# Norm-weight broadcast through the tensor engine, a second scratch tile for the K statistics, and the split of the mixed activations pulled into a peeled last round

A Trainium2 kernel in raw Bass, reviewed for correctness before it was run.

## The reference

~~~python
import math
import jax, jax.numpy as jnp
from jax import lax
import numpy as np
D_MODEL = 2048
BATCH = 1
SEQ = 512
DEPTH = 1
MIX_WIDTH = D_MODEL
ATTN_WIDTH = MIX_WIDTH // 2
POOL_WIDTH = MIX_WIDTH - ATTN_WIDTH
HEAD_DIM = 64
N_ATTN_HEADS = ATTN_WIDTH // (2 * HEAD_DIM)
ROT_DIM = HEAD_DIM // 4
ROPE_THETA = 500000.0
POOL_WINDOWS = (2, 4, 8, 16)
N_POOL_GROUPS = len(POOL_WINDOWS)
POOL_GROUP = POOL_WIDTH // N_POOL_GROUPS
IN_WIDTH = 4 * ATTN_WIDTH + 2 * POOL_WIDTH
Q_BLOCK = 128
EPS = 1e-6
kernel_name = 'hybrid_diffattn_pool_block'
def lambda_init(layer_idx):
    return 0.8 - 0.6 * math.exp(-0.3 * (layer_idx - 1))
def rms_norm(x, w):
    xf = x.astype(jnp.float32)
    y = xf * lax.rsqrt(jnp.mean(xf * xf, axis=-1, keepdims=True) + EPS)
    return (y * w.astype(jnp.float32)).astype(x.dtype)
def rope_partial(t, cos, sin):
    half = ROT_DIM // 2
    tf = t.astype(jnp.float32)
    t1 = tf[..., :half]
    t2 = tf[..., half:ROT_DIM]
    out = jnp.concatenate([t1 * cos - t2 * sin, t2 * cos + t1 * sin, tf[..., ROT_DIM:]], axis=-1)
    return out.astype(t.dtype)
def diff_attention(q, k, v, q_norm_w, k_norm_w, lq1, lk1, lq2, lk2, subln_w, lam_init):
    B, S, _ = q.shape
    H, d = N_ATTN_HEADS, HEAD_DIM
    q = rms_norm(q.reshape(B, S, H, 2, d), q_norm_w)
    k = rms_norm(k.reshape(B, S, H, 2, d), k_norm_w)
    pos = jnp.arange(S, dtype=jnp.float32)
    inv_freq = ROPE_THETA ** (-jnp.arange(0, ROT_DIM, 2, dtype=jnp.float32) / ROT_DIM)
    ang = pos[:, None] * inv_freq[None, :]
    cos = jnp.cos(ang)[None, :, None, None, :]
    sin = jnp.sin(ang)[None, :, None, None, :]
    q = rope_partial(q, cos, sin)
    k = rope_partial(k, cos, sin)
    vh = v.reshape(B, S, H, 2 * d).transpose(0, 2, 1, 3)
    kt = k.transpose(0, 2, 3, 1, 4)
    nb = S // Q_BLOCK
    qb = q.reshape(B, nb, Q_BLOCK, H, 2, d).transpose(1, 0, 3, 4, 2, 5)
    f32 = jnp.float32
    lam = (jnp.exp(jnp.sum(lq1.astype(f32) * lk1.astype(f32)))
           - jnp.exp(jnp.sum(lq2.astype(f32) * lk2.astype(f32))) + lam_init)
    scale = 1.0 / math.sqrt(d)
    def block(qblk):
        s = jnp.einsum('bhcqd,bhckd->bhcqk', qblk, kt).astype(f32) * scale
        p = jax.nn.softmax(s, axis=-1)
        a = p[:, :, 0] - lam * p[:, :, 1]
        return jnp.einsum('bhqk,bhke->bhqe', a.astype(vh.dtype), vh)
    o = lax.map(block, qb)
    o = o.transpose(1, 0, 3, 2, 4).reshape(B, S, H, 2 * d)
    o = rms_norm(o, subln_w) * (1.0 - lam_init)
    return o.reshape(B, S, ATTN_WIDTH)
def centred_mean(u, w):
    B, S, C = u.shape
    lo = w // 2
    hi = w - 1 - lo
    up = jnp.pad(u.astype(jnp.float32), ((0, 0), (lo + 1, hi), (0, 0)))
    c = lax.cumsum(up, axis=1)
    total = c[:, w:w + S] - c[:, :S]
    pos = jnp.arange(S)
    cnt = (jnp.minimum(pos + hi, S - 1) - jnp.maximum(pos - lo, 0) + 1).astype(jnp.float32)
    return total / cnt[None, :, None]
def multiscale_pool(u, w_pool, pool_scale):
    B, S, _ = u.shape
    ug = u.reshape(B, S, N_POOL_GROUPS, POOL_GROUP)
    diffs = [centred_mean(ug[:, :, g], w) - ug[:, :, g].astype(jnp.float32)
             for g, w in enumerate(POOL_WINDOWS)]
    dg = jnp.stack(diffs, axis=2).astype(u.dtype)
    y = jnp.einsum('bsgc,gcd->bsgd', dg, w_pool).reshape(B, S, POOL_WIDTH)
    return y * pool_scale
def setup_inputs(seed: int = 0) -> dict:
    key = jax.random.key(seed)
    ks = jax.random.split(key, 14)
    nrm = jax.random.normal
    f32 = jnp.float32
    x = nrm(ks[0], (BATCH, SEQ, D_MODEL), f32)
    norm_w = 1.0 + 0.02 * nrm(ks[1], (DEPTH, D_MODEL), f32)
    w_in = nrm(ks[2], (DEPTH, D_MODEL, IN_WIDTH), f32) * D_MODEL ** -0.5
    q_norm_w = 1.0 + 0.02 * nrm(ks[3], (DEPTH, HEAD_DIM), f32)
    k_norm_w = 1.0 + 0.02 * nrm(ks[4], (DEPTH, HEAD_DIM), f32)
    lambda_q1 = 0.1 * nrm(ks[5], (DEPTH, HEAD_DIM), f32)
    lambda_k1 = 0.1 * nrm(ks[6], (DEPTH, HEAD_DIM), f32)
    lambda_q2 = 0.1 * nrm(ks[7], (DEPTH, HEAD_DIM), f32)
    lambda_k2 = 0.1 * nrm(ks[8], (DEPTH, HEAD_DIM), f32)
    subln_w = 1.0 + 0.02 * nrm(ks[9], (DEPTH, 2 * HEAD_DIM), f32)
    w_pool = nrm(ks[10], (DEPTH, N_POOL_GROUPS, POOL_GROUP, POOL_GROUP), f32) * POOL_GROUP ** -0.5
    pool_scale = 1.0 + 0.02 * nrm(ks[11], (DEPTH, POOL_WIDTH), f32)
    w_out = nrm(ks[12], (DEPTH, MIX_WIDTH, D_MODEL), f32) * MIX_WIDTH ** -0.5
    return {'x': x, 'norm_w': norm_w, 'w_in': w_in, 'q_norm_w': q_norm_w, 'k_norm_w': k_norm_w,
            'lambda_q1': lambda_q1, 'lambda_k1': lambda_k1, 'lambda_q2': lambda_q2, 'lambda_k2': lambda_k2,
            'subln_w': subln_w, 'w_pool': w_pool, 'pool_scale': pool_scale, 'w_out': w_out}
def reference(x, norm_w, w_in, q_norm_w, k_norm_w, lambda_q1, lambda_k1, lambda_q2, lambda_k2,
              subln_w, w_pool, pool_scale, w_out):
    A, P = ATTN_WIDTH, POOL_WIDTH
    for l in range(DEPTH):
        h = rms_norm(x, norm_w[l])
        proj = h @ w_in[l]
        q, k, v, g_a, u_p, g_p = jnp.split(proj, [A, 2 * A, 3 * A, 4 * A, 4 * A + P], axis=-1)
        attn = diff_attention(q, k, v, q_norm_w[l], k_norm_w[l], lambda_q1[l], lambda_k1[l],
                              lambda_q2[l], lambda_k2[l], subln_w[l], lambda_init(l + 1))
        pool = multiscale_pool(u_p, w_pool[l], pool_scale[l])
        mixed = jnp.concatenate([attn * jax.nn.silu(g_a), pool * jax.nn.silu(g_p)], axis=-1)
        x = x + mixed @ w_out[l]
    return x
_drawn_inputs = setup_inputs
def setup_inputs(seed=0):
    import zlib
    import numpy as np
    out = dict(_drawn_inputs(seed))
    spreads = {}
    factors = {'norm_w': 3.41,
     'q_norm_w': 7.305,
     'k_norm_w': 8.0,
     'lambda_q1': 8.0,
     'lambda_q2': 3.2,
     'lambda_k2': 4.922,
     'subln_w': 8.0,
     'pool_scale': 8.0}
    for name, (base, spread) in spreads.items():
        noise = np.random.default_rng([zlib.crc32(name.encode()), seed]).standard_normal(out[name].shape)
        drawn = base * np.exp(spread * noise) if base else spread * noise
        out[name] = __import__('jax').numpy.asarray(drawn.astype(out[name].dtype))
    for name, factor in factors.items():
        out[name] = (out[name] * factor).astype(out[name].dtype)
    return out
~~~

## The kernel before

This version passed the check below.

Parts that the change does not touch are left out, as marked.

~~~python
import math
from contextlib import ExitStack
import concourse.bass as bass
from concourse import mybir
F32 = mybir.dt.float32
F32R = mybir.dt.float32r
ALU = mybir.AluOpType
ACT = mybir.ActivationFunctionType
AX_X = mybir.AxisListType.X
P = 128
HEAD_DIM = 64
N_WINDOWS = 4
EPS = 1e-6
LAMBDA_INIT = 0.2
PAD = 8
RAW_SLOTS = 4
W_SLOTS = 4
def hybrid_block(nc, x, norm_w, w_in, q_norm_w, k_norm_w, lq1, lk1, lq2, lk2, subln_w, w_pool,
                 pool_scale, w_out, identity, pair_ones, rope_cos, rope_sin, inv_count, out):
    SEQ, D = x.shape
    KT = D // P
    ST = SEQ // P
    A = w_in.shape[1] // 6
    GC = 256
    ROUNDS = A // GC
    UNITS, HALVES = 24, 48
    G_UNITS, G_HALVES = 4, 8
    IN_HALVES = ROUNDS * HALVES
    NC = 512
    CHUNKS = D // NC
    C_UNITS, C_HALVES = KT // 2, KT
    START = 1
    CREDIT = ST + START
    ITEMS = 2 * ST
    SCALE = 1.0 / math.sqrt(HEAD_DIM)
    XW = SEQ + 2 * PAD
    Q, K, V, GA, U, GP = range(6)
    with ExitStack() as ctx:
        def sb(name, shape, dt=F32):
            return ctx.enter_context(nc.sbuf_tensor(name, shape, dt))
        def sem(name):
            return ctx.enter_context(nc.semaphore(name))
# ... lines 43 to 66 left out
        cos_t = sb("cos_t", [P, SEQ])
        sin_t = sb("sin_t", [P, SEQ])
        ident = sb("ident", [P, P])
        ones_pair = sb("ones_pair", [P, P])
        ones_pair_r = sb("ones_pair_r", [P, P], F32R)
        ones_all_r = sb("ones_all_r", [P, P], F32R)
        qw = sb("qw", [P, 1])
        kw = sb("kw", [P, 1])
        sw = sb("sw", [P, 1])
        eps_t = sb("eps_t", [P, 1])
        p_scale = sb("p_scale", [P, 2])
        lam_in = sb("lam_in", [P, 4, HEAD_DIM])
        lam_prod = sb("lam_prod", [P, 2, HEAD_DIM])
        lam_sum = sb("lam_sum", [P, 2])
        lam_exp = sb("lam_exp", [P, 2])
        neg_lam = sb("neg_lam", [P, 1])
        x_ss = sb("x_ss", [P, ST])
        x_rms = sb("x_rms", [P, ST])
        x_rstd = sb("x_rstd", [P, ST])
# ... lines 86 to 90 left out
        ps = ctx.enter_context(nc.psum_tensor("ps", [P, 8, 512], F32))
        S0, TB, OB = 4, 6, 7
        OUT_BANKS = ((0, 1, TB, OB), (2, 3, S0, S0 + 1))
        x_rows = mixed[:, :].rearrange("p (t n) -> p t n", t=ST)
        norm_row = work[:, 0:D]
        def wk(i):
            return work[:, i * 2 * XW:(i + 1) * 2 * XW].rearrange("p (c n) -> p c n", c=2)[:, :, PAD:PAD + SEQ]
        def wk_cols(i, a, b):
            return work[:, i * 2 * XW:(i + 1) * 2 * XW].rearrange("p (c n) -> p c n", c=2)[:, :, a:b]
        def twice(t):
            return t[:, :].unsqueeze(1).to_broadcast([P, 2, SEQ])
        const_in = sem("const_in")
        lam_loaded = sem("lam_loaded")
        norm_row_in = sem("norm_row_in")
        x_in = [sem(f"x_in{i}") for i in range(ST)]
        ident_in, q_moved, k_moved = sem("ident_in"), sem("q_moved"), sem("k_moved")
        q_low_ready, squares_low_ready = sem("q_low_ready"), sem("squares_low_ready")
        x_squared, x_rms_ready, x_normed = sem("x_squared"), sem("x_rms_ready"), sem("x_normed")
        x_transposed, h_hi_ready, h_lo_ready = sem("x_transposed"), sem("h_hi_ready"), sem("h_lo_ready")
        setup_step, lam_summed, lam_exped = sem("setup_step"), sem("lam_summed"), sem("lam_exped")
        raw_in = [sem(f"raw_in{i}") for i in range(RAW_SLOTS)]
        w_hi_ready, w_lo_ready, w_used = sem("w_hi_ready"), sem("w_lo_ready"), sem("w_used")
        wp_in, inv_in, scale_in = sem("wp_in"), sem("inv_in"), sem("scale_in")
        squares_ready, squares_summed, log_ready, rstd_ready = (
            sem("squares_ready"), sem("squares_summed"), sem("log_ready"), sem("rstd_ready"))
        qk_normed, dve_step = sem("qk_normed"), sem("dve_step")
        qk_rotated, qk_hi_ready, k_low_ready = sem("qk_rotated"), sem("qk_hi_ready"), sem("k_low_ready")
        evacuated = sem("evacuated")
        v_transposed, v_hi_ready, v_lo_ready = sem("v_transposed"), sem("v_hi_ready"), sem("v_lo_ready")
        scored, max_ready, exp_done, attn_ready = sem("scored"), sem("max_ready"), sem("exp_done"), sem("attn_ready")
        at_transposed, at_hi_ready, at_lo_ready = sem("at_transposed"), sem("at_hi_ready"), sem("at_lo_ready")
        head_done, head_normed, head_mixed = sem("head_done"), sem("head_normed"), sem("head_mixed")
        wp_hi_ready, wp_lo_ready = sem("wp_hi_ready"), sem("wp_lo_ready")
        diff_ready, diff_hi_ready, diff_lo_ready = sem("diff_ready"), sem("diff_hi_ready"), sem("diff_lo_ready")
        pool_done, pool_mixed = sem("pool_done"), sem("pool_mixed")
        m_hi_ready, m_lo_ready = sem("m_hi_ready"), sem("m_lo_ready")
        res_in = [sem(f"res_in{i}") for i in range(CHUNKS)]
        out_tile_done, out_added, out_stored = sem("out_tile_done"), sem("out_added"), sem("out_stored")
        w_in_rows = w_in.rearrange("(k p) n -> p k n", p=P)
        w_out_rows = w_out.rearrange("(k p) n -> p k n", p=P)
        x_tiles = x.rearrange("(t p) n -> p t n", p=P)
        out_tiles = out.rearrange("(t p) n -> p t n", p=P)
        block = ctx.enter_context(nc.Block())
        @block.sync
        def _(sp):
            for t in range(ST):
                sp.dma_start(x_rows[:, t, :], x_tiles[:, t, :]).then_inc(x_in[t], 16)
                if t == 0:
                    sp.dma_start(norm_row, norm_w.to_broadcast([P, D])).then_inc(norm_row_in, 16)
            def load_in(unit, rnd):
                g, j = divmod(unit, G_UNITS)
                sp.dma_start(raw[:, unit % RAW_SLOTS, :].rearrange("p (k n) -> p k n", k=4),
                             w_in_rows[:, 4 * j:4 * j + 4, bass.ds(rnd * GC + g * A, GC)]
                             ).then_inc(raw_in[unit % RAW_SLOTS], 16)
            def load_out(j, chunk):
                sp.dma_start(raw[:, j % RAW_SLOTS, :].rearrange("p (k n) -> p k n", k=2),
                             w_out_rows[:, 2 * j:2 * j + 2, bass.ds(chunk * NC, NC)]
                             ).then_inc(raw_in[j % RAW_SLOTS], 16)
# ... lines 149 to 155 left out
            for n, src in enumerate((lq1, lq2, lk1, lk2)):
                sp.dma_start(lam_in[:, n, :], src.to_broadcast([P, HEAD_DIM])).then_inc(lam_loaded, 16)
            def swap_halves(unit, rnd):
                if unit == 8:
                    sp.wait_ge(q_low_ready, rnd * 2 + 2)
                    sp.dma_start(q_stack[64:128, 0].bitcast(F32), q_low[0:64].bitcast(F32)).then_inc(q_moved, 16)
                    sp.dma_start(q_stack[0:64, 1].bitcast(F32), q_low[64:128].bitcast(F32)).then_inc(q_moved, 16)
# ... lines 163 to 187 left out
            for j in range(C_UNITS):
                sp.wait_ge(w_lo_ready, IN_HALVES + 2 * j + 2)
                nxt = j + RAW_SLOTS
                load_out(nxt % C_UNITS, nxt // C_UNITS)
                if j % 2 == 1:
                    c = j // 2
                    sp.wait_ge(m_lo_ready, ST * (c + 1))
                    sp.dma_start(x_rows_of(mixed, c, ST, SEQ), x_tiles[:, :, c * NC:(c + 1) * NC]
                                 ).then_inc(res_in[c], 16)
            with sp.Fori(1, CHUNKS - 1) as c:
                for j in range(C_UNITS):
                    sp.wait_ge(w_lo_ready, c * C_HALVES + IN_HALVES + 2 * j + 2)
                    nxt = j + RAW_SLOTS
                    if nxt < C_UNITS:
# ... lines 202 to 210 left out
            for j in range(C_UNITS - RAW_SLOTS):
                sp.wait_ge(w_lo_ready, c * C_HALVES + IN_HALVES + 2 * j + 2)
                load_out(j + RAW_SLOTS, c)
            sp.wait_ge(out_added, c * ST + CREDIT)
            sp.dma_start(out_tiles[:, :, (c - 1) * NC:c * NC],
                         x_rows_of(mixed, c - 1, ST, SEQ)).then_inc(out_stored, 16)
            for t in range(ST):
                sp.wait_ge(out_added, c * ST + CREDIT + t + 1)
                sp.dma_start(out_tiles[:, t, c * NC:(c + 1) * NC],
                             x_rows_of(mixed, c, ST, SEQ)[:, t, :]).then_inc(out_stored, 16)
            sp.wait_ge(out_stored, 16 * (CHUNKS - 1 + ST))
        @block.tensor
        def _(pe):
            for t in range(ST):
                pe.wait_ge(x_normed, t + 1)
                if t == 0:
                    pe.wait_ge(ident_in, 16)
                for b in range(2):
                    if t >= 2:
                        pe.wait_ge(h_lo_ready, 2 * (t - 2) + b + 1)
                    bank = 4 * (t % 2) + 2 * b
                    for i in range(8):
                        last = nc.tensor.transpose(ps[:, bank + i // 4, (i % 4) * P:(i % 4 + 1) * P],
                                                   x_rows[:, t, (8 * b + i) * P:(8 * b + i + 1) * P],
                                                   ident[:, :])
                    last.then_inc(x_transposed, 1)
            def products(dst, pairs, first, final):
                for i, (lhs, rhs) in enumerate(pairs):
                    last = nc.tensor.matmul(dst, lhs, rhs, start=first and i == 0,
                                            stop=final and i == len(pairs) - 1, skip_group_check=True)
                return last
            with pe.Fori(0, ROUNDS) as r:
                for m in range(HALVES):
# ... lines 244 to 267 left out
                    for kk in range(2):
                        k = 2 * hk + kk
                        for c in range(2):
                            wcol = slice(kk * GC + c * P, kk * GC + (c + 1) * P)
                            last = products(ps[:, bank + c, :], [(w_lo[:, slot, wcol], h_hi[:, k, :])],
                                            False, k == KT - 1)
                    last.then_inc(w_used, 1)
                    if m in (10, 17):
                        n = int(m == 17)
                        pe.wait_ge(squares_low_ready, r * 4 + n + 1)
                        if n == 0:
                            pe.wait_ge(pool_mixed, r * 2 + START)
                        else:
                            pe.wait_ge(rstd_ready, r * 4 + 1 + START)
                        for c in range(2):
                            last = products(ps[:, S0 + c, :], [(ones_pair_r[:, :], sq_hi[:, c, :]),
                                                               (ones_pair_r[:, :], sq_lo[:, c, :])], True, True)
                        last.then_inc(squares_summed, 1)
                    if m == 25:
                        pe.wait_ge(evacuated, r * 4 + 1 + START)
                        pe.wait_ge(rstd_ready, r * 4 + START)
                        pe.wait_ge(head_normed, r * 2 + START)
                        for h in range(2):
                            for t in range(ST):
                                last = nc.tensor.transpose(ps[:, TB + h, t * P:(t + 1) * P],
                                                           wk(4)[:, h, t * P:(t + 1) * P], ident[:, :])
                            last.then_inc(v_transposed, 1)
                    i, odd = divmod(m - 24, 2)
                    if 0 <= i < ITEMS and not odd:
# ... lines 297 to 303 left out
                        for c in range(2):
                            stacked = q_stack[:, c, h, t * P:(t + 1) * P]
                            last = products(ps[:, S0 + c, :], [(stacked, kh_twice[:, c, h, :]),
                                                               (stacked, kl_twice[:, c, h, :])], True, True)
                        last.then_inc(scored, 1)
                    i, odd = divmod(m - 27, 2)
                    if 0 <= i < ITEMS and not odd:
# ... lines 311 to 315 left out
                        for t in range(ST):
                            last = nc.tensor.transpose(ps[:, TB, t * P:(t + 1) * P],
                                                       probs[:, 0, t * P:(t + 1) * P], ident[:, :])
                        last.then_inc(at_transposed, 1)
                    if m in (35, 43):
                        h = int(m == 43)
# ... lines 322 to 326 left out
                        for t in range(ST):
                            cols = slice(t * P, (t + 1) * P)
                            last = products(ps[:, OB, :],
                                            [(v_hi[:, h, cols], at_hi[:, t, :]), (v_hi[:, h, cols], at_lo[:, t, :]),
                                             (v_lo[:, h, cols], at_hi[:, t, :])], t == 0, t == ST - 1)
                        last.then_inc(head_done, 1)
                    if m in (41, 45):
                        h = int(m == 45)
# ... lines 335 to 337 left out
                        products(ps[:, TB if h else S0, :], [(ones_all_r[:, :], hsq_hi), (ones_all_r[:, :], hsq_lo)],
                                 True, True).then_inc(squares_summed, 1)
                    if m == 47:
                        pe.wait_ge(diff_lo_ready, r + 1 + START)
                        pe.wait_ge(wp_lo_ready, r + 1 + START)
                        pe.wait_ge(rstd_ready, r * 4 + 3 + START)
                        for c in range(2):
                            for k in range(2):
                                wcol = slice(k * GC + c * P, k * GC + (c + 1) * P)
                                last = products(ps[:, S0 + c, :],
                                                [(wp_hi[:, wcol], diff_hi[:, k, :]), (wp_hi[:, wcol], diff_lo[:, k, :]),
                                                 (wp_lo[:, wcol], diff_hi[:, k, :])],
                                                k == 0, k == 1)
                        last.then_inc(pool_done, 1)
            pe.wait_ge(evacuated, ROUNDS * 4 - 1 + START)
            pe.wait_ge(rstd_ready, ROUNDS * 4 + START)
            pe.wait_ge(head_normed, ROUNDS * 2 + START)
            with pe.Fori(0, CHUNKS // 2) as two:
                for j in range(2 * C_HALVES):
# ... lines 357 to 360 left out
                    if j == C_HALVES:
                        pe.wait_ge(evacuated, ROUNDS * 4 + START)
                        pe.wait_ge(pool_mixed, ROUNDS * 2 + START)
                    if b == 0:
                        pe.wait_ge(m_lo_ready, k + 1)
                    pe.wait_ge(w_hi_ready, two * (2 * C_HALVES) + IN_HALVES + j + 1)
                    pe.wait_ge(w_lo_ready, two * (2 * C_HALVES) + IN_HALVES + j + 1)
                    for t in range(ST):
                        cols = slice(t * P, (t + 1) * P)
                        last = products(ps[:, OUT_BANKS[b][t], :],
                                        [(h_hi[:, k, cols], w_hi[:, slot, :]), (h_lo[:, k, cols], w_hi[:, slot, :]),
                                         (h_hi[:, k, cols], w_lo[:, slot, :])], k == 0, k == KT - 1)
                        if k == KT - 1 and t < ST - 1:
                            last.then_inc(out_tile_done, 1)
                    last.then_inc(w_used, 1)
        @block.scalar
        def _(act):
            act.dma_start(ident[:, :], identity).then_inc(ident_in, 16)
            nc.scalar.preload_act_table(ACT.Sqrt)
            for started in (evacuated, rstd_ready):
                act.sem_inc(started, START)
            act.wait_ge(setup_step, 1)
            def x_high(t):
                for b in range(2):
                    act.wait_ge(x_transposed, 2 * t + b + 1)
                    bank = 4 * (t % 2) + 2 * b
                    nc.scalar.copy(h_hi[:, 8 * b:8 * b + 8, t * P:(t + 1) * P],
                                   ps[:, bank:bank + 2, :].rearrange("p b (k s) -> p (b k) s", s=P)
                                   ).then_inc(h_hi_ready, 1)
# ... lines 390 to 398 left out
            x_high(ST - 1)
            def split_high(h, rnd, base=0, rounds=HALVES):
                unit, part = divmod(h, 2)
                if part == 0:
                    act.wait_ge(raw_in[unit % RAW_SLOTS],
                                (rnd * (rounds // 2 // RAW_SLOTS) + (base // 2 + unit) // RAW_SLOTS + 1) * 16)
                if h >= W_SLOTS or base:
                    act.wait_ge(w_used, rnd * rounds + base + h - W_SLOTS + 1)
                nc.scalar.copy(w_hi[:, h % W_SLOTS, :], raw[:, unit % RAW_SLOTS, part * 512:part * 512 + 512]
                               ).then_inc(w_hi_ready, 1)
            for h in range(W_SLOTS):
                split_high(h, 0)
            act.wait_ge(lam_summed, 1)
            nc.scalar.activation(lam_exp[:, :], lam_sum[:, :], ACT.Exp).then_inc(lam_exped, 1)
            def rstd(dst, src, width, count):
                act.wait_ge(squares_summed, count)
                nc.scalar.activation(dst, src, ACT.Ln, bias=eps_t[:, :], scale=1.0 / width).then_inc(log_ready, 1)
                act.wait_ge(log_ready, count)
                nc.scalar.activation(dst, dst, ACT.Exp, scale=-0.5).then_inc(rstd_ready, 1)
            def squares(full, high, src):
                nc.scalar.activation(full, src, ACT.Square).then_inc(squares_ready, 1)
                nc.scalar.activation(high, src, ACT.Square).then_inc(squares_ready, 1)
            with act.Fori(0, ROUNDS) as r:
                for m in range(1, HALVES + 1):
                    split_high(m + 3, r)
                    if m == 4:
                        act.wait_ge(wp_lo_ready, r + START)
                        act.wait_ge(pool_mixed, r * 2 + START)
                        act.dma_start(wp_raw[:, :].rearrange("p (k n) -> p k n", k=2),
                                      w_pool[:, bass.ds(r * 2, 2), :]).then_inc(wp_in, 16)
                        act.dma_start(inv_cnt[:, :], inv_count[bass.ds(r, 1), :].to_broadcast([P, SEQ])
                                      ).then_inc(inv_in, 16)
                        act.dma_start(p_scale[:, :], pool_scale[:, bass.ds(r * 2, 2)]).then_inc(scale_in, 16)
                    if m in (8, 16):
                        n = m // 8 - 1
                        if n == 0:
                            nc.scalar.preload_act_table_set(LN_EXP)
                        act.wait_ge(w_used, r * HALVES + m)
                        if n == 0:
                            act.wait_ge(pool_mixed, r * 2 + START)
                        else:
                            act.wait_ge(q_low_ready, r * 2 + 2)
                        squares(wk(0), sq_hi, ps[:, 2 * n:2 * n + 2, :])
                    if m in (11, 18):
                        n = int(m == 18)
                        rstd(wk(0), ps[:, S0:S0 + 2, :], HEAD_DIM, r * 4 + n + 1)
                    if m in (14, 22):
                        n = (m - 14) // 8
                        act.wait_ge(qk_rotated, r * 2 + n + 1)
                        for c in range(2):
                            rows = slice(64 * c, 64 * c + 64)
                            nc.scalar.copy((q_stack, kh_twice)[n][rows, c], wk(0)[rows]).then_inc(qk_hi_ready, 1)
                    if m == 24:
                        act.wait_ge(w_used, r * HALVES + 24)
                        act.wait_ge(diff_lo_ready, r + START)
                        nc.scalar.copy(wk(4), ps[:, 0:2, :]).then_inc(evacuated, 1)
                    if m == 26:
                        for h in range(2):
                            act.wait_ge(v_transposed, r * 2 + h + 1)
                            nc.scalar.copy(v_hi[:, h, :], ps[:, TB + h, :]).then_inc(v_hi_ready, 1)
                    if m == 33:
                        nc.scalar.preload_act_table(ACT.Silu)
                        act.wait_ge(w_used, r * HALVES + 32)
                        act.wait_ge(head_mixed, r * 2 + START)
                        nc.scalar.activation(gate[:, :, :], ps[:, 2:4, :], ACT.Silu).then_inc(evacuated, 1)
                        nc.scalar.preload_act_table_set(LN_EXP)
# ... lines 465 to 480 left out
                    if m in (39, 44):
                        h = int(m == 44)
                        act.wait_ge(head_done, r * 2 + h + 1)
                        act.wait_ge(head_mixed, r * 2 + h + START)
                        act.wait_ge(scored, r * ITEMS + ITEMS)
                        squares(head_out[:, :], hsq_hi, ps[:, OB, :])
                    if m == 41:
                        act.wait_ge(wp_in, r * 16 + 16)
                        nc.scalar.copy(wp_hi, wp_raw[:, :]).then_inc(wp_hi_ready, 1)
                    if m == 40:
                        act.wait_ge(w_used, r * HALVES + 40)
                        act.wait_ge(k_low_ready, r * 2 + 2)
                        nc.scalar.copy(wk(0), ps[:, 0:2, :]).then_inc(evacuated, 1)
                    if m == 42:
                        rstd(head_out[:, :], ps[:, S0, :], 2 * HEAD_DIM, r * 4 + 3)
                    if m == 46:
                        act.wait_ge(diff_ready, r + 1)
                        nc.scalar.copy(diff_hi, wk(4)).then_inc(diff_hi_ready, 1)
                        rstd(head_out[:, :], ps[:, TB, :], 2 * HEAD_DIM, r * 4 + 4)
                        nc.scalar.preload_act_table(ACT.Silu)
                    if m == 48:
                        act.wait_ge(w_used, r * HALVES + HALVES)
                        nc.scalar.activation(wk(0), ps[:, 2:4, :], ACT.Silu).then_inc(evacuated, 1)
            act.wait_ge(w_used, IN_HALVES)
            def mixed_high(k):
                if k < 8:
                    act.wait_ge(head_mixed, k + 1 + START)
                else:
                    act.wait_ge(pool_mixed, k - 7 + START)
                nc.scalar.copy(h_hi[:, k, :], mixed[:, k * SEQ:(k + 1) * SEQ]).then_inc(m_hi_ready, 1)
            for k in range(KT):
                mixed_high(k)
                if k >= W_SLOTS - 1:
                    split_high(k + 1, 0, IN_HALVES)
            for h in range(KT + 1, CHUNKS * C_HALVES):
                split_high(h, 0, IN_HALVES)
        @block.vector
        def _(dve):
            steps = [0]
            def setup(ins):
                steps[0] += 1
                ins.then_inc(setup_step, 1)
                dve.wait_ge(setup_step, steps[0])
            setup(nc.vector.memset(eps_t[:, :], EPS))
            dve.sem_inc(out_added, CREDIT)
            for started in (head_normed, head_mixed, pool_mixed, wp_lo_ready, diff_lo_ready):
                dve.sem_inc(started, START)
            def x_low(t):
                for b in range(2):
                    dve.wait_ge(h_hi_ready, 2 * t + b + 1)
                    bank = 4 * (t % 2) + 2 * b
                    nc.vector.tensor_tensor(h_lo[:, 8 * b:8 * b + 8, t * P:(t + 1) * P],
                                            ps[:, bank:bank + 2, :].rearrange("p b (k s) -> p (b k) s", s=P),
                                            h_hi[:, 8 * b:8 * b + 8, t * P:(t + 1) * P].bitcast(F32), ALU.subtract
                                            ).then_inc(h_lo_ready, 1)
            dve.wait_ge(norm_row_in, 16)
            for t in range(ST):
                dve.wait_ge(x_rms_ready, t + 1)
                setup(nc.vector.reciprocal(x_rstd[:, t:t + 1], x_rms[:, t:t + 1]))
                nc.vector.scalar_tensor_tensor(out=x_rows[:, t, :], in0=x_rows[:, t, :], scalar=x_rstd[:, t:t + 1],
                                               in1=norm_row, op0=ALU.mult, op1=ALU.mult).then_inc(x_normed, 1)
                if t >= 1:
                    x_low(t - 1)
            dve.wait_ge(x_normed, ST)
            setup(nc.vector.memset(wk_cols(0, 0, PAD), 0.0))
            setup(nc.vector.memset(wk_cols(0, PAD + SEQ, XW), 0.0))
            x_low(ST - 1)
            def split_low(h, rnd, base=0, rounds=HALVES):
                unit, part = divmod(h, 2)
                dve.wait_ge(w_hi_ready, rnd * rounds + base + h + 1)
                nc.vector.tensor_tensor(w_lo[:, h % W_SLOTS, :],
                                        raw[:, unit % RAW_SLOTS, part * 512:part * 512 + 512],
                                        w_hi[:, h % W_SLOTS, :].bitcast(F32), ALU.subtract).then_inc(w_lo_ready, 1)
            for h in range(W_SLOTS):
                split_low(h, 0)
            dve.wait_ge(lam_loaded, 64)
            setup(nc.vector.tensor_tensor(lam_prod[:, :, :], lam_in[:, 0:2, :], lam_in[:, 2:4, :], ALU.mult))
            nc.vector.reduce_sum(lam_sum[:, :], lam_prod[:, :, :], AX_X).then_inc(lam_summed, 1)
            dve.wait_ge(const_in, CONSTS * 16)
            setup(nc.vector.tensor_scalar(sw[:, :], sw[:, :], 1.0 - LAMBDA_INIT, None, ALU.mult))
            setup(nc.vector.tensor_copy(ones_pair_r[:, :], ones_pair[:, :]))
            setup(nc.vector.memset(ones_all_r[:, :].bitcast(F32), 1.0))
            dve.wait_ge(lam_exped, 1)
            setup(nc.vector.tensor_tensor(neg_lam[:, :], lam_exp[:, 1:2], lam_exp[:, 0:1], ALU.subtract))
            setup(nc.vector.tensor_scalar(neg_lam[:, :], neg_lam[:, :], LAMBDA_INIT, None, ALU.subtract))
            with dve.Fori(0, ROUNDS) as r:
                step = [0]
                def chain(ins):
                    step[0] += 1
                    ins.then_inc(dve_step, 1)
                    dve.wait_ge(dve_step, r * STEPS + step[0])
                for m in range(1, HALVES + 1):
                    split_low(m + 3, r)
                    if m in (9, 17):
                        n = (m - 9) // 8
                        dve.wait_ge(squares_ready, r * 8 + 2 * n + 2)
                        nc.vector.tensor_tensor(sq_lo, wk(0), sq_hi.bitcast(F32), ALU.subtract
                                                ).then_inc(squares_low_ready, 1)
                    if m in (40, 45):
                        h = int(m == 45)
                        dve.wait_ge(squares_ready, r * 8 + 2 * h + 6)
                        nc.vector.tensor_tensor(hsq_lo, head_out[:, :], hsq_hi.bitcast(F32), ALU.subtract
                                                ).then_inc(squares_low_ready, 1)
                    if m in (12, 19):
                        n = int(m == 19)
                        dve.wait_ge(rstd_ready, r * 4 + n + 1 + START)
                        nc.vector.scalar_tensor_tensor(out=wk(0), in0=ps[:, 2 * n:2 * n + 2, :],
                                                       scalar=(qw, kw)[n][:, :], in1=wk(0),
                                                       op0=ALU.mult, op1=ALU.mult).then_inc(qk_normed, 1)
                        dve.wait_ge(qk_normed, r * 2 + n + 1)
                        nc.vector.tensor_tensor(wk(2), wk(0), twice(cos_t), ALU.mult)
                        chain(nc.vector.stream_shuffle(wk(1), wk(0), ROPE_PARTNER))
                    if m in (13, 20):
                        chain(nc.vector.tensor_tensor(wk(1), wk(1), twice(sin_t), ALU.mult))
                    if m in (14, 21):
                        nc.vector.tensor_tensor(wk(0), wk(2), wk(1), ALU.add).then_inc(qk_rotated, 1)
                    if m in (15, 22):
                        n = int(m == 22)
                        if n == 1:
                            dve.wait_ge(q_moved, r * 32 + 32)
                        for c in range(2):
                            rows = slice(64 * c, 64 * c + 64)
                            dve.wait_ge(qk_hi_ready, r * 4 + 2 * n + c + 1)
                            nc.vector.tensor_tensor(kl_twice[rows, c] if n else q_low[rows], wk(0)[rows],
                                                    (q_stack, kh_twice)[n][rows, c].bitcast(F32), ALU.subtract
                                                    ).then_inc((q_low_ready, k_low_ready)[n], 1)
                    i, odd = divmod(m - 25, 2)
                    if 0 <= i <= ITEMS and not odd:
# ... lines 609 to 629 left out
                    if m == 26:
                        for h in range(2):
                            dve.wait_ge(v_hi_ready, r * 2 + h + 1)
                            nc.vector.tensor_tensor(v_lo[:, h, :], ps[:, TB + h, :], v_hi[:, h, :].bitcast(F32),
                                                    ALU.subtract).then_inc(v_lo_ready, 1)
                    if m == 42:
                        dve.wait_ge(wp_hi_ready, r + 1)
                        nc.vector.tensor_tensor(wp_lo, wp_raw[:, :], wp_hi.bitcast(F32),
                                                ALU.subtract).then_inc(wp_lo_ready, 1)
                    if m == 41:
                        dve.wait_ge(evacuated, r * 4 + 3 + START)
                        chain(nc.vector.tensor_tensor(wk_cols(1, 1, 527), wk_cols(0, 0, 526), wk_cols(0, 1, 527),
                                                      ALU.add))
                    if m in (43, 47):
# ... lines 644 to 649 left out
                        nc.vector.tensor_tensor(mixed[:, bass.ds(r * (2 * SEQ) + h * SEQ, SEQ)], head_out[:, :],
                                                gate[:, h, :], ALU.mult).then_inc(head_mixed, 1)
                    if m == 43:
                        chain(nc.vector.tensor_tensor(wk_cols(2, 2, 526), wk_cols(1, 1, 525), wk_cols(1, 3, 527),
# ... lines 654 to 658 left out
                    if m == 45:
# ... lines 660 to 662 left out
                        chain(nc.vector.tensor_tensor(wk(4), chosen, twice(inv_cnt), ALU.mult))
                        nc.vector.tensor_tensor(wk(4), wk(4), wk(0), ALU.subtract).then_inc(diff_ready, 1)
                    if m == 46:
                        dve.wait_ge(diff_hi_ready, r + 1)
                        nc.vector.tensor_tensor(diff_lo, wk(4), diff_hi.bitcast(F32), ALU.subtract
                                                ).then_inc(diff_lo_ready, 1)
                    if m == 48:
                        dve.wait_ge(pool_done, r + 1)
                        dve.wait_ge(scale_in, r * 16 + 16)
                        dve.wait_ge(evacuated, r * 4 + 4 + START)
                        for c in range(2):
                            nc.vector.scalar_tensor_tensor(
                                out=mixed[:, bass.ds(r * (2 * SEQ) + (8 + c) * SEQ, SEQ)], in0=ps[:, S0 + c, :],
                                scalar=p_scale[:, c:c + 1], in1=wk(0)[:, c, :], op0=ALU.mult, op1=ALU.mult
                            ).then_inc(pool_mixed, 1)
                assert step[0] == STEPS, step[0]
            def mixed_low(k):
                dve.wait_ge(m_hi_ready, k + 1)
                nc.vector.tensor_tensor(h_lo[:, k, :], mixed[:, k * SEQ:(k + 1) * SEQ],
                                        h_hi[:, k, :].bitcast(F32), ALU.subtract).then_inc(m_lo_ready, 1)
            def add_x(chunk):
                dve.wait_ge(res_in[chunk], 16)
                for t in range(ST):
                    if t < ST - 1:
                        dve.wait_ge(out_tile_done, (ST - 1) * chunk + t + 1)
                    else:
                        dve.wait_ge(w_used, IN_HALVES + C_HALVES * (chunk + 1))
                    tile = mixed[:, (ST * chunk + t) * SEQ:(ST * chunk + t + 1) * SEQ]
                    nc.vector.tensor_tensor(tile, ps[:, OUT_BANKS[chunk % 2][t], :], tile, ALU.add
                                            ).then_inc(out_added, 1)
            for k in range(KT):
                mixed_low(k)
                if k >= W_SLOTS - 1:
                    split_low(k + 1, 0, IN_HALVES)
            for h in range(KT + 1, CHUNKS * C_HALVES):
                split_low(h, 0, IN_HALVES)
                if h % C_HALVES == 3 and h > C_HALVES:
                    add_x(h // C_HALVES - 1)
            add_x(CHUNKS - 1)
CONSTS = 8
LN_EXP = "natural_log_exp_and_others"
STEPS = 33
ROPE_PARTNER = list(range(8, 16)) + list(range(0, 8)) + list(range(16, 32))
def x_rows_of(mixed, chunk, tiles, width):
    return mixed[:, chunk * tiles * width:(chunk + 1) * tiles * width].rearrange("p (t n) -> p t n", t=tiles)
def kernel(x, norm_w, w_in, q_norm_w, k_norm_w, lambda_q1, lambda_k1, lambda_q2, lambda_k2, subln_w,
           w_pool, pool_scale, w_out):
    import numpy as np
    import concourse.bacc as bacc
    from concourse.bass_utils import run_bass_kernel_spmd
# ... lines 713 to 740 left out
    args = [nc.dram_tensor(f"in_{n}", a.shape, mybir.dt.from_np(a.dtype), kind="ExternalInput").ap()
            for n, a in arrays.items()]
    out = nc.dram_tensor("out", (seq, d), F32, kind="ExternalOutput").ap()
# ... lines 744 to 747 left out
~~~

## The change

The change shortens the start and the phase boundary of the kernel. A single row of `norm_w` is loaded, spread over the partitions by a ones-row matmul into four PSUM banks, and copied back, replacing a 128-way broadcast DMA. K's squares and rstd get their own scratch `wk(3)`, so the scalar engine need not wait for Q's low part. The last round is peeled on the scalar and vector engines so that the first four `mixed` tiles are split into `h_hi`/`h_lo` while the input projection is still finishing.

~~~diff
--- before.py
+++ after.py
@@ -72,8 +72,9 @@
         ones_all_r = sb("ones_all_r", [P, P], F32R)
         qw = sb("qw", [P, 1])
         kw = sb("kw", [P, 1])
         sw = sb("sw", [P, 1])
+        ones_row = sb("ones_row", [1, P])
         eps_t = sb("eps_t", [P, 1])
         p_scale = sb("p_scale", [P, 2])
         lam_in = sb("lam_in", [P, 4, HEAD_DIM])
         lam_prod = sb("lam_prod", [P, 2, HEAD_DIM])
@@ -102,8 +103,9 @@
         const_in = sem("const_in")
         lam_loaded = sem("lam_loaded")
         norm_row_in = sem("norm_row_in")
         x_in = [sem(f"x_in{i}") for i in range(ST)]
+        norm_spread = sem("norm_spread")
         ident_in, q_moved, k_moved = sem("ident_in"), sem("q_moved"), sem("k_moved")
         q_low_ready, squares_low_ready = sem("q_low_ready"), sem("squares_low_ready")
         x_squared, x_rms_ready, x_normed = sem("x_squared"), sem("x_rms_ready"), sem("x_normed")
         x_transposed, h_hi_ready, h_lo_ready = sem("x_transposed"), sem("h_hi_ready"), sem("h_lo_ready")
@@ -134,10 +136,8 @@
         @block.sync
         def _(sp):
             for t in range(ST):
                 sp.dma_start(x_rows[:, t, :], x_tiles[:, t, :]).then_inc(x_in[t], 16)
-                if t == 0:
-                    sp.dma_start(norm_row, norm_w.to_broadcast([P, D])).then_inc(norm_row_in, 16)
             def load_in(unit, rnd):
                 g, j = divmod(unit, G_UNITS)
                 sp.dma_start(raw[:, unit % RAW_SLOTS, :].rearrange("p (k n) -> p k n", k=4),
                              w_in_rows[:, 4 * j:4 * j + 4, bass.ds(rnd * GC + g * A, GC)]
@@ -220,8 +220,14 @@
                              x_rows_of(mixed, c, ST, SEQ)[:, t, :]).then_inc(out_stored, 16)
             sp.wait_ge(out_stored, 16 * (CHUNKS - 1 + ST))
         @block.tensor
         def _(pe):
+            pe.wait_ge(norm_row_in, 16)
+            pe.wait_ge(setup_step, 2)
+            for c in range(D // 512):
+                last = nc.tensor.matmul(ps[:, 4 + c, :], ones_row[0:1, :], norm_row[0:1, c * 512:(c + 1) * 512],
+                                        start=True, stop=True)
+            last.then_inc(norm_spread, 1)
             for t in range(ST):
                 pe.wait_ge(x_normed, t + 1)
                 if t == 0:
                     pe.wait_ge(ident_in, 16)
@@ -374,8 +380,9 @@
                             last.then_inc(out_tile_done, 1)
                     last.then_inc(w_used, 1)
         @block.scalar
         def _(act):
+            act.dma_start(norm_row[0:1, :], norm_w).then_inc(norm_row_in, 16)
             act.dma_start(ident[:, :], identity).then_inc(ident_in, 16)
             nc.scalar.preload_act_table(ACT.Sqrt)
             for started in (evacuated, rstd_ready):
                 act.sem_inc(started, START)
@@ -417,9 +424,16 @@
                 nc.scalar.activation(dst, dst, ACT.Exp, scale=-0.5).then_inc(rstd_ready, 1)
             def squares(full, high, src):
                 nc.scalar.activation(full, src, ACT.Square).then_inc(squares_ready, 1)
                 nc.scalar.activation(high, src, ACT.Square).then_inc(squares_ready, 1)
-            with act.Fori(0, ROUNDS) as r:
+            def mixed_high(k):
+                act.wait_ge(w_used, IN_HALVES - G_HALVES + k // 2 + 1)
+                if k < 8:
+                    act.wait_ge(head_mixed, k + 1 + START)
+                else:
+                    act.wait_ge(pool_mixed, k - 7 + START)
+                nc.scalar.copy(h_hi[:, k, :], mixed[:, k * SEQ:(k + 1) * SEQ]).then_inc(m_hi_ready, 1)
+            def act_round(r, last_round=False):
                 for m in range(1, HALVES + 1):
                     split_high(m + 3, r)
                     if m == 4:
                         act.wait_ge(wp_lo_ready, r + START)
@@ -435,14 +449,12 @@
                             nc.scalar.preload_act_table_set(LN_EXP)
                         act.wait_ge(w_used, r * HALVES + m)
                         if n == 0:
                             act.wait_ge(pool_mixed, r * 2 + START)
-                        else:
-                            act.wait_ge(q_low_ready, r * 2 + 2)
-                        squares(wk(0), sq_hi, ps[:, 2 * n:2 * n + 2, :])
+                        squares(wk(3 * n), sq_hi, ps[:, 2 * n:2 * n + 2, :])
                     if m in (11, 18):
                         n = int(m == 18)
-                        rstd(wk(0), ps[:, S0:S0 + 2, :], HEAD_DIM, r * 4 + n + 1)
+                        rstd(wk(3 * n), ps[:, S0:S0 + 2, :], HEAD_DIM, r * 4 + n + 1)
                     if m in (14, 22):
                         n = (m - 14) // 8
                         act.wait_ge(qk_rotated, r * 2 + n + 1)
                         for c in range(2):
@@ -500,20 +512,16 @@
                         nc.scalar.preload_act_table(ACT.Silu)
                     if m == 48:
                         act.wait_ge(w_used, r * HALVES + HALVES)
                         nc.scalar.activation(wk(0), ps[:, 2:4, :], ACT.Silu).then_inc(evacuated, 1)
-            act.wait_ge(w_used, IN_HALVES)
-            def mixed_high(k):
-                if k < 8:
-                    act.wait_ge(head_mixed, k + 1 + START)
-                else:
-                    act.wait_ge(pool_mixed, k - 7 + START)
-                nc.scalar.copy(h_hi[:, k, :], mixed[:, k * SEQ:(k + 1) * SEQ]).then_inc(m_hi_ready, 1)
-            for k in range(KT):
-                mixed_high(k)
-                if k >= W_SLOTS - 1:
-                    split_high(k + 1, 0, IN_HALVES)
-            for h in range(KT + 1, CHUNKS * C_HALVES):
+                    if last_round and 44 <= m < 48:
+                        mixed_high(m - 44)
+            with act.Fori(0, ROUNDS - 1) as r:
+                act_round(r)
+            act_round(ROUNDS - 1, last_round=True)
+            for h in range(W_SLOTS, CHUNKS * C_HALVES):
+                if h < KT:
+                    mixed_high(h)
                 split_high(h, 0, IN_HALVES)
         @block.vector
         def _(dve):
             steps = [0]
@@ -521,8 +529,9 @@
                 steps[0] += 1
                 ins.then_inc(setup_step, 1)
                 dve.wait_ge(setup_step, steps[0])
             setup(nc.vector.memset(eps_t[:, :], EPS))
+            setup(nc.vector.memset(ones_row[:, :], 1.0))
             dve.sem_inc(out_added, CREDIT)
             for started in (head_normed, head_mixed, pool_mixed, wp_lo_ready, diff_lo_ready):
                 dve.sem_inc(started, START)
             def x_low(t):
@@ -532,9 +541,10 @@
                     nc.vector.tensor_tensor(h_lo[:, 8 * b:8 * b + 8, t * P:(t + 1) * P],
                                             ps[:, bank:bank + 2, :].rearrange("p b (k s) -> p (b k) s", s=P),
                                             h_hi[:, 8 * b:8 * b + 8, t * P:(t + 1) * P].bitcast(F32), ALU.subtract
                                             ).then_inc(h_lo_ready, 1)
-            dve.wait_ge(norm_row_in, 16)
+            dve.wait_ge(norm_spread, 1)
+            setup(nc.vector.tensor_copy(norm_row.rearrange("p (b n) -> p b n", b=4), ps[:, 4:8, :]))
             for t in range(ST):
                 dve.wait_ge(x_rms_ready, t + 1)
                 setup(nc.vector.reciprocal(x_rstd[:, t:t + 1], x_rms[:, t:t + 1]))
                 nc.vector.scalar_tensor_tensor(out=x_rows[:, t, :], in0=x_rows[:, t, :], scalar=x_rstd[:, t:t + 1],
@@ -562,9 +572,13 @@
             setup(nc.vector.memset(ones_all_r[:, :].bitcast(F32), 1.0))
             dve.wait_ge(lam_exped, 1)
             setup(nc.vector.tensor_tensor(neg_lam[:, :], lam_exp[:, 1:2], lam_exp[:, 0:1], ALU.subtract))
             setup(nc.vector.tensor_scalar(neg_lam[:, :], neg_lam[:, :], LAMBDA_INIT, None, ALU.subtract))
-            with dve.Fori(0, ROUNDS) as r:
+            def mixed_low(k):
+                dve.wait_ge(m_hi_ready, k + 1)
+                nc.vector.tensor_tensor(h_lo[:, k, :], mixed[:, k * SEQ:(k + 1) * SEQ],
+                                        h_hi[:, k, :].bitcast(F32), ALU.subtract).then_inc(m_lo_ready, 1)
+            def dve_round(r, last_round=False):
                 step = [0]
                 def chain(ins):
                     step[0] += 1
                     ins.then_inc(dve_step, 1)
@@ -573,9 +587,9 @@
                     split_low(m + 3, r)
                     if m in (9, 17):
                         n = (m - 9) // 8
                         dve.wait_ge(squares_ready, r * 8 + 2 * n + 2)
-                        nc.vector.tensor_tensor(sq_lo, wk(0), sq_hi.bitcast(F32), ALU.subtract
+                        nc.vector.tensor_tensor(sq_lo, wk(3 * n), sq_hi.bitcast(F32), ALU.subtract
                                                 ).then_inc(squares_low_ready, 1)
                     if m in (40, 45):
                         h = int(m == 45)
                         dve.wait_ge(squares_ready, r * 8 + 2 * h + 6)
@@ -584,9 +598,9 @@
                     if m in (12, 19):
                         n = int(m == 19)
                         dve.wait_ge(rstd_ready, r * 4 + n + 1 + START)
                         nc.vector.scalar_tensor_tensor(out=wk(0), in0=ps[:, 2 * n:2 * n + 2, :],
-                                                       scalar=(qw, kw)[n][:, :], in1=wk(0),
+                                                       scalar=(qw, kw)[n][:, :], in1=wk(3 * n),
                                                        op0=ALU.mult, op1=ALU.mult).then_inc(qk_normed, 1)
                         dve.wait_ge(qk_normed, r * 2 + n + 1)
                         nc.vector.tensor_tensor(wk(2), wk(0), twice(cos_t), ALU.mult)
                         chain(nc.vector.stream_shuffle(wk(1), wk(0), ROPE_PARTNER))
@@ -674,13 +688,14 @@
                             nc.vector.scalar_tensor_tensor(
                                 out=mixed[:, bass.ds(r * (2 * SEQ) + (8 + c) * SEQ, SEQ)], in0=ps[:, S0 + c, :],
                                 scalar=p_scale[:, c:c + 1], in1=wk(0)[:, c, :], op0=ALU.mult, op1=ALU.mult
                             ).then_inc(pool_mixed, 1)
+                    if last_round and 44 <= m < 48:
+                        mixed_low(m - 44)
                 assert step[0] == STEPS, step[0]
-            def mixed_low(k):
-                dve.wait_ge(m_hi_ready, k + 1)
-                nc.vector.tensor_tensor(h_lo[:, k, :], mixed[:, k * SEQ:(k + 1) * SEQ],
-                                        h_hi[:, k, :].bitcast(F32), ALU.subtract).then_inc(m_lo_ready, 1)
+            with dve.Fori(0, ROUNDS - 1) as r:
+                dve_round(r)
+            dve_round(ROUNDS - 1, last_round=True)
             def add_x(chunk):
                 dve.wait_ge(res_in[chunk], 16)
                 for t in range(ST):
                     if t < ST - 1:
@@ -689,13 +704,11 @@
                         dve.wait_ge(w_used, IN_HALVES + C_HALVES * (chunk + 1))
                     tile = mixed[:, (ST * chunk + t) * SEQ:(ST * chunk + t + 1) * SEQ]
                     nc.vector.tensor_tensor(tile, ps[:, OUT_BANKS[chunk % 2][t], :], tile, ALU.add
                                             ).then_inc(out_added, 1)
-            for k in range(KT):
-                mixed_low(k)
-                if k >= W_SLOTS - 1:
-                    split_low(k + 1, 0, IN_HALVES)
-            for h in range(KT + 1, CHUNKS * C_HALVES):
+            for h in range(W_SLOTS, CHUNKS * C_HALVES):
+                if h < KT:
+                    mixed_low(h)
                 split_low(h, 0, IN_HALVES)
                 if h % C_HALVES == 3 and h > C_HALVES:
                     add_x(h // C_HALVES - 1)
             add_x(CHUNKS - 1)
~~~

## The check

The check is the build for the chip, then a run in the instruction-level simulator with its race detector on. The run must end, and the outputs must be finite and agree with the reference within bounds. The ways it can end:

A. it passes
B. a data race: two accesses to the same memory (SBUF, PSUM or DRAM) that nothing orders, a PSUM bank conflict among them
C. a semaphore race: a wait that different increments can meet, or an increment or clear that is not ordered with a wait and can change what the wait sees
D. deadlock or hang: instructions wait on each other for ever, whether the build finds the cycle, the simulator stops, or the run times out
E. NaN or inf turns up in an output or on the way
F. wrong values: finite, but they differ from the reference by more than the check allows
G. a read of memory that was never written or still holds another tile's data, or an access out of bounds
H. the build refuses the kernel: no space, an operand or instruction that the hardware rules do not allow, or a check of the builder such as low-precision accumulation
I. the chip stops the program with an error

## The review, before the run

Numbers used: ROUNDS=4, HALVES=48, IN_HALVES=192, KT=16, ST=4, START=1.

**Early overwrite of `h_hi`/`h_lo`.** This is the riskiest part.
- The last readers of tile k are the GP halves. Global half 184 + k//2 reads `h_hi[:, k, :]`, so `w_used` must reach 185 + k//2. `IN_HALVES - G_HALVES + k // 2 + 1` is exactly that.
- At m=44, `split_high(47)` has already waited for `w_used` 188, so the first four tiles do not stall.
- `mixed_low(k)` writes `h_lo` only after `m_hi_ready` k+1, so it inherits the order.
- The source slots 0..3 belong to rounds 0 and 1, and `head_mixed` k+2 covers them. Slot 15 needs `pool_mixed` 9 = START + 8.

**Deadlock in the peeled round.** The vector engine now waits for the scalar engine at the end of m=44..47.
- Scalar m=44 needs `head_mixed` from vector m=43 and `head_done` from PE m=43, whose attention inputs come from vector m≤42.
- Scalar m=45 needs PE half 44, whose low weights come from vector m=41.
- Scalar m=46 needs `diff_ready` and `squares_low_ready` from vector m=45, both issued before `mixed_low(1)`.
- Scalar m=47 needs PE half 46, whose low weights come from vector m=43.
- No wait points forward.

**Output phase coverage.** C halves 0..3 are split at m=45..48, and the loop does 4..63. `mixed_*` covers 0..3, then 4..15. Both engines run `mixed` then `split` for each h, so `m_hi_ready` and `w_hi_ready` match. `add_x` still fires at h=19, 35 and 51.

**PE starting the output phase sooner.** Chunk 0 writes banks 0, 1, 6, 7.
- Before it, PE waits for `evacuated` 16 (U copied), `rstd_ready` 17 (TB read) and `head_normed` 9 (OB).
- Scalar m=48 reads banks 2, 3 and vector m=48 reads 4, 5, so no bank is shared. Chunk 1 waits for `evacuated` 17 and `pool_mixed` 9.
- The residual DMA into chunk 0 waits for `m_lo_ready` 4. The m=48 writes go to slots 14 and 15.

**`wk(3)` and the dropped `q_low_ready` wait.**
- The old wait guarded `wk(0)`, which K's squares no longer touch.
- The vector engine overwrites `wk(0)` at m=19 after its own Q read at m=15. The order runs from `sq_lo` (m=17) through `squares_low_ready`, PE, `squares_summed` and scalar to `rstd_ready`. The scalar reads of Q were awaited through `qk_hi_ready`.
- The pool stage's use of `wk(3)` in the previous round precedes `pool_mixed` 2r+1, awaited at m=8.
- `sq_hi` reuse is ordered by `squares_summed`, awaited at scalar m=11.
- `sq_hi` cannot share bytes with `q_low`: the old code would already have raced the `q_moved` DMA.

**Norm row.**
- PE waits for `norm_row_in` 16 and `setup_step` 2. Only vector `setup` calls visibly raise the latter, and the second one is the `ones_row` memset.
- Four fp32 matmuls with K=1, M=128, N=512 each fill one bank with `start=True`. The Trainium skill's PSUM page limits a matmul output to one bank of 512 fp32, which this meets.
- The last matmul raises `norm_spread`. The skill's TensorE page says matmuls complete in program order.
- The vector copy reads banks 4–7 and overwrites partition 0 only after that. PE reuses banks 4–7 at t=1, behind `x_normed` 2.
- Multiplying by 1.0 with one contraction row adds no sum. Only partition 0 of `ones_row` and of the loaded row is read, so nothing unwritten enters.

**Peeling.** r becomes the integer 3. `bass.ds` already takes integers in `load_out`, and waits take integers everywhere. `STEPS` is still asserted per round, and 3·33 + step continues the count.

**Least trust.** The omitted declarations deserve it. `ones_row` costs 512 bytes on every partition of a crowded SBUF, and the scratch for the setup squares is not shown. If that scratch were PSUM banks 4–7 it would meet the new broadcast. The existing transposes alternate over all eight banks, which makes that unlikely.

Chances: A 0.86, B 0.04, C 0.01, D 0.03, E 0.01, F 0.02, G 0.01, H 0.02, I 0.00.

Forecast: A

## The result

The version passed the check.

## Which parts matter

Each of these was run through the same check:

- the change without its part at lines 138 to 378 (from `if t == 0:`) of the kernel before: deadlocked ("DeadlockException: Deadlock detected! / simulate(): machine quiescent with 18 timeline(s) still parked — deadlock: /   core 0 I-2140: parked on SemWait { wait: SyncWait { sync_type: semaphore, id: 116, ant_name: Some("x_transposed"), wait_mode: sem_ge_imm, wait_value: Some(1), wait_reg: None }, receive_overhead_ns: 8 }")
- the change without its part at lines 504 to 536 (from `act.wait_ge(w_used, IN_HALVES)`) of the kernel before: read memory that it had not written, or went out of bounds ("RuntimeError: Attempt to read data for sbuf tensor ones_row (id: 34) accessed memory that's uninitialized")

## Why

The full change passed the check, so its orderings held in the simulator. Two runs with a part left out show what the new broadcast path depends on.

**Norm row.** The path is a chain. The scalar queue loads one row and raises `norm_row_in`. PE waits for that and for `pe.wait_ge(setup_step, 2)`, then issues four matmuls into banks 4 to 7. The last raises `norm_spread`, and vector copies after `dve.wait_ge(norm_spread, 1)`.

The run without lines 138 to 378 brings back the broadcast DMA and drops the scalar row load, the PE matmuls and their increment, but keeps the vector wait on `norm_spread`. In code order:
- Vector stands at `norm_spread`, before the loop that raises `x_normed`.
- PE's `pe.wait_ge(x_normed, t + 1)` comes before the transposes that raise `x_transposed`.
- Scalar's `act.wait_ge(x_transposed, 2 * t + b + 1)` gives 1 only for t=0, b=0, which is the value in the message.

So scalar waits for PE, PE for vector, and vector for an increment that no longer exists.

The run without lines 504 to 536 drops the `ones_row` memset and the vector wait and copy, but keeps PE's wait. `setup_step` counts every `setup` call, so the first `reciprocal` can now supply the second count. PE passes and reads `ones_row` unwritten, as the error says. In the full change the memset is the second `setup` call, so the count means what PE needs.

PE next uses banks 4 to 7 at t=1, behind `x_normed` 2, which vector raises after the copy.

**Early split.** The last readers of tile k are in global half 184 + k//2. `act.wait_ge(w_used, IN_HALVES - G_HALVES + k // 2 + 1)` asks for 185 + k//2, exactly the completion of that half. At m=44 `split_high(47)` has already waited for 144 + 44 = 188, so the four pulled-in tiles need at most 186 and do not stall. With `k // 2` in place of `k // 2 + 1`, the formula would ask one half too few for every tile; but 188 is already awaited before tiles 0 to 3, and scalar's m=48 waits for 192 before tiles 4 to 15, so the slip should stay hidden here (not run). `mixed_low` writes `h_lo` only after `m_hi_ready`, so it inherits the order.

**Peeled round.** Vector now waits for scalar at the end of m=44 to 47. Scalar's m=46 needs `diff_ready` and, through PE's `squares_summed`, the `squares_low_ready` of the second head, and vector issues both inside m=45, before `mixed_low(1)`. Had `mixed_low(2)` stood two trips earlier, at the end of m=44, vector would have waited for the end of scalar's m=46, which needs the `diff_ready` that vector issues at m=45 (not run).

**`wk(3 * n)`.** The dropped `q_low_ready` wait protected `wk(0)`. K's squares now go to `wk(3)`, and vector reads `in1=wk(3 * n)`. Vector's overwrite of `wk(0)` at m=19 follows its own Q read at m=15 through `sq_lo`, PE and `rstd_ready`. Leaving just one of the four `wk(3 * n)` uses at `wk(0)` would have made the K path read or write the wrong scratch (not run).

**Not settled.** The second partial run also removed the scalar calls to `act_round`, but stopped at the `ones_row` read, so it says nothing about the early split. No run isolates the `w_used` formula, the new scratch or the peeling. Whether the version is faster is not shown.

## On a chip

No run above was on a chip. By the code, the PSUM hand-over of banks 4 to 7 rests on increments attached to engine instructions (the last matmul, the vector copy and the product that raises `x_normed`), not to sequencer instructions; the Trainium skill's page "PSUM — Partial Sum Buffer" requires this of the producing instruction. Whether an fp32 matmul by 1.0 returns `norm_w` bit for bit on silicon is stated by nothing shown.

## The review in hindsight

The forecast A was right. Two steps decided it. For the norm row the review tied PE's count to one instruction: "the second one is the `ones_row` memset". The run without that memset shows that this was the point to check, since PE then read `ones_row` unwritten. For the peeled round it listed what scalar needs at each of m=44 to 47 and placed every supplier earlier on vector or PE, ending with "No wait points forward".

The review did not go on to say that `setup_step` 2 is a bare count which another `setup` call would satisfy if the memset were missing or moved behind it; that is a gap in depth, not an error. Its remaining doubts, the SBUF room for `ones_row` and the scratch of the setup squares, concerned lines that are left out, and it said so.

## What to carry to other kernels

When a wait uses a counter that many instructions raise, name the exact instruction that supplies the count: the run without the memset let another increment satisfy PE's wait and ended in an unwritten read. When a change moves data through a new engine, pair each new wait with its new increment, because a wait whose increment is gone hangs when no other increment can satisfy it, as the run without the PE part did. Let the producing instruction carry the increment.
